# A change to a kernel

A Trainium2 kernel in Tile. Each change is traced through the code before it is run; then its result is given, and at the end why.

## The inputs

From the reference program:

~~~python
D_MODEL = 1024
BATCH = 1
SEQ = 1024
DEPTH = 1
DEC_BATCH = 1
DEC_SEQ = 2048
PAST_LEN = 128
GRID_W = 64
NA_HEADS = 8
NA_HEAD_DIM = 64
NA_WIDTH = NA_HEADS * NA_HEAD_DIM
WIN_R = 8
WIN_C = 16
Q_BLOCK_C = 16
K_BLOCK_C = 32
DN_HEADS = 4
DN_HEAD_DIM = 128
DN_WIDTH = DN_HEADS * DN_HEAD_DIM
CONV_K = 5
CHUNK = 64
N_DIR = 2
EPS = 1e-6
PROJ_SIZES = (3 * NA_WIDTH, NA_WIDTH, 3 * DN_WIDTH, DN_WIDTH, N_DIR * DN_HEADS, N_DIR * DN_HEADS, D_MODEL, D_MODEL)
D_IN = 3 * NA_WIDTH + NA_WIDTH + 3 * DN_WIDTH + DN_WIDTH + 2 * N_DIR * DN_HEADS + 2 * D_MODEL
kernel_name = "hybrid_natten_gdn_encoder"
_drawn_inputs = setup_inputs
def setup_inputs(seed: int = 0) -> dict:
    key = jax.random.key(seed)
    ks = jax.random.split(key, 14)
    nrm = jax.random.normal
    x_prompt = nrm(ks[0], (BATCH, SEQ, D_MODEL), jnp.float32)
    x_sample = nrm(ks[1], (DEC_BATCH, DEC_SEQ, D_MODEL), jnp.float32)
    norm_g = 1.0 + 0.02 * nrm(ks[2], (DEPTH, D_MODEL), jnp.float32)
    w_in = nrm(ks[3], (DEPTH, D_MODEL, D_IN), jnp.float32) * D_MODEL ** -0.5
    attn_q_norm_g = 1.0 + 0.02 * nrm(ks[4], (DEPTH, NA_HEAD_DIM), jnp.float32)
    attn_k_norm_g = 1.0 + 0.02 * nrm(ks[5], (DEPTH, NA_HEAD_DIM), jnp.float32)
    attn_rpb = 0.02 * nrm(ks[6], (DEPTH, NA_HEADS, 2 * WIN_R - 1, 2 * WIN_C - 1), jnp.float32)
    dn_conv_w = nrm(ks[7], (DEPTH, CONV_K, 3 * DN_WIDTH), jnp.float32) * CONV_K ** -0.5
    dn_a_log = jnp.log(jax.random.uniform(ks[8], (DEPTH, N_DIR, DN_HEADS), jnp.float32, minval=1.0, maxval=16.0))
    dt = jnp.exp(jax.random.uniform(ks[9], (DEPTH, N_DIR, DN_HEADS), jnp.float32,
                                    minval=math.log(1e-3), maxval=math.log(1e-1)))
    dn_dt_bias = dt + jnp.log(-jnp.expm1(-dt))
    dn_norm_g = 1.0 + 0.02 * nrm(ks[10], (DEPTH, DN_HEAD_DIM), jnp.float32)
    w_branch_a = nrm(ks[11], (DEPTH, NA_WIDTH, D_MODEL), jnp.float32) * NA_WIDTH ** -0.5
    w_branch_b = nrm(ks[12], (DEPTH, DN_WIDTH, D_MODEL), jnp.float32) * DN_WIDTH ** -0.5
    w_out = nrm(ks[13], (DEPTH, D_MODEL, D_MODEL), jnp.float32) * D_MODEL ** -0.5
    return {"x_prompt": x_prompt, "x_sample": x_sample, "norm_g": norm_g, "w_in": w_in,
            "attn_q_norm_g": attn_q_norm_g, "attn_k_norm_g": attn_k_norm_g, "attn_rpb": attn_rpb,
            "dn_conv_w": dn_conv_w, "dn_a_log": dn_a_log, "dn_dt_bias": dn_dt_bias, "dn_norm_g": dn_norm_g,
            "w_branch_a": w_branch_a, "w_branch_b": w_branch_b, "w_out": w_out}
def setup_inputs(seed=0):
    import zlib
    import numpy as np
    out = dict(_drawn_inputs(seed))
    spreads = {}
    factors = {'norm_g': 5.43,
     'attn_q_norm_g': 8.0,
     'attn_k_norm_g': 8.0,
     'attn_rpb': 112.337,
     'dn_norm_g': 23.926}
    for name, (base, spread) in spreads.items():
        noise = np.random.default_rng([zlib.crc32(name.encode()), seed]).standard_normal(out[name].shape)
        drawn = base * np.exp(spread * noise) if base else spread * noise
        out[name] = __import__('jax').numpy.asarray(drawn.astype(out[name].dtype))
    for name, factor in factors.items():
        out[name] = (out[name] * factor).astype(out[name].dtype)
    return out
~~~

## The kernel

This version passes the check below. Parts that the changes do not touch are left out, as marked.

~~~python
from contextlib import ExitStack
import numpy as np
import concourse.bass as bass
import concourse.tile as tile
from concourse import bass_isa, mybir
F32 = mybir.dt.float32
F16 = mybir.dt.float16
BF16 = mybir.dt.bfloat16
I32 = mybir.dt.int32
AF = mybir.ActivationFunctionType
ALU = mybir.AluOpType
AX = mybir.AxisListType
PSUM = bass.MemoryType.PSUM
DRAM = bass.MemoryType.DRAM
MUL, ADD, SUB, MAX, MIN = ALU.mult, ALU.add, ALU.subtract, ALU.max, ALU.min
D = 1024
# ... lines 17 to 19 left out
BLK = 512
NB = 6
# ... lines 22 to 34 left out
def emit(nc, tc, x_prompt, x_sample, norm_g, w_in, attn_q_norm_g, attn_k_norm_g, attn_rpb, dn_conv_w, dn_a_log,
         dn_dt_bias, dn_norm_g, w_branch_a, w_branch_b, w_out, cst, y_prompt, y_sample):
    class Pinned:
# ... lines 38 to 41 left out
        def __getattr__(self, name):
            f = getattr(self.eng, name)
            def call(*a, **k):
# ... lines 45 to 52 left out
                if self.on:
                    if self.last is not None:
                        tc.add_manual_dep(i.ins, self.last.ins.name,
# ... lines 56 to 60 left out
    V, S, G, T, SY = (Pinned(e) for e in (nc.vector, nc.scalar, nc.gpsimd, nc.tensor, nc.sync))
    win = w_in[0]
    def pool(name, bufs=1, side=None, space=None):
        kw = {}
        if space is not None:
            kw["space"] = space
        if side is not None:
            kw["side"] = side
        p = tc.tile_pool(name=name, bufs=bufs, **kw)
        return p, p.__enter__()
    def close(p):
        p.__exit__(None, None, None)
# ... lines 73 to 85 left out
    def allmax(sm, m2, m, ps):
        n = m.shape[1]
        for a in range(0, n, ps[2]):
            c = min(ps[2], n - a)
            pm = ps[0].tile([128, ps[2], 128], F32, name="pm", tag=ps[1])
# ... lines 91 to 96 left out
        S.activation(hi, st, AF.Identity, scale=s)
        V.scalar_tensor_tensor(lo, in0=st, scalar=s, in1=hi, op0=MUL, op1=SUB)
    def gemm(ps, whi, wlo, hh, hl, kt=8, c0=0, c1=128, t0=0, t1=512):
# ... lines 100 to 103 left out
    HB = BLK // 2
    hdr = [dr.tile([128, 2, 2, 8, HB], F16, name=f"hdr{b}") for b in range(NB)]
    obd = [dr.tile([512, BLK], F32, name=f"obd{b}") for b in range(NB)]
    zad = [dr.tile([512, BLK], F32, name=f"zad{b}") for b in range(NB)]
    szd = [dr.tile([512, BLK], F32, name=f"szd{b}") for b in range(NB)]
    gtd = [dr.tile([16, 128, HB], F32, name=f"gtd{i}") for i in range(2 * NB)]
# ... lines 110 to 122 left out
    def deltanet():
        SLOTS, UNITS, MOST, FIRST, LAST = 7, 34.0, 3000, (0, 4), (3, 5)
        sm = opn("sm", bufs=4)
# ... lines 126 to 128 left out
        wk = opn("wk", bufs=2)
# ... lines 130 to 135 left out
        sn = 0
        later, mids, ends_ = {}, [], []
        gens = {c: [] for c in "SOIFHW"}
        def at(n, f, *a):
            later.setdefault(sn + n, []).append((f, a))
# ... lines 141 to 146 left out
        def advance(cs, most=None):
# ... lines 148 to 227 left out
        def load_x(g):
            xt = slot.tile([128, D], F32, name="xt", tag="IT")
# ... lines 230 to 259 left out
        def rows():
            def group(g):
                if x2:
                    xt, rs = x2.pop(0)
                else:
                    xt = load_x(g)
# ... lines 266 to 277 left out
        def rows_h():
            for n in range(1, 12):
# ... lines 280 to 283 left out
                for i in range(2):
                    while not ahead:
                        yield
                    g, xt = ahead.pop(0)
# ... lines 288 to 295 left out
        def factors(a, b, ts):
            n = b - a
            m3 = sm.tile([128, 3, 8], F32, name="wma", bufs=2)
            m, m2, p = (m3[:, i] for i in range(3))
# ... lines 300 to 302 left out
            for c in range(0, n, 4):
                pm = ps_tr.tile([128, 4, 128], F32, name="pm", tag="tr")
# ... lines 305 to 333 left out
            st = wk.tile([128, n, src.shape[1]], F32, name="wst", tag="xt", bufs=2)
# ... lines 335 to 358 left out
            t.st = slot.tile([128, 8, 128], F32, name="wst", tag=tag)
# ... lines 360 to 410 left out
        def weights(k):
# ... lines 412 to 418 left out
            for p in range(1, 5):
# ... lines 420 to 432 left out
                if p < 4:
                    for s in streams[4:]:
                        for _ in range(2):
                            if extra:
                                i, src = extra.pop(0)
# ... lines 438 to 452 left out
            m2 = sm.tile([128, 2], F32, name="am2", bufs=1)
# ... lines 454 to 456 left out
            m2 = sm.tile([128, 3], F32, name="am3", bufs=1)
# ... lines 458 to 460 left out
            for j, c in enumerate((QA, KA, VA)):
# ... lines 462 to 464 left out
                sts = [staged(win[:, c:c + 128], i) for i in range(2)]
# ... lines 466 to 476 left out
                t = ps_mm.tile([128, 2, HB], F32, name="pp", tag="mm")
# ... lines 478 to 500 left out
        def evacuate(t, n, pp):
# ... lines 502 to 511 left out
            th = wk.tile([128, HB], F32, name="thz", bufs=3)
# ... lines 513 to 524 left out
        def raw_tables(n, hj):
            pb = halfbank()[:, 0:32].rearrange("p (a b) -> p a b", a=2)
            for c in range(2):
                cs = slice(128 * c, 128 * c + 128)
# ... lines 529 to 538 left out
        def products():
            work, nxt, tabled = [], 0, 0
            while work or nxt < 60:
# ... lines 542 to 569 left out
                else:
                    t = x[0]
                    pp = halfbank()
# ... lines 573 to 585 left out
        def tables(u):
            be, al = ba[:, :, 0:8], ba[:, :, 8:16]
            def tl(name, bufs=3):
                return wk.tile([128, 8, 8], F32, name=name, bufs=bufs)
# ... lines 590 to 629 left out
            pr = ps_tr.tile([128, 128], F32, name="pr", tag="tr")
# ... lines 631 to 642 left out
        class Conv:
# ... lines 644 to 655 left out
            def silu(self):
                th = self.rv(0)
# ... lines 658 to 660 left out
        def operands(h, b):
# ... lines 662 to 679 left out
            done = lambda i: end(convdone.add, (6 * h + b, i))
# ... lines 681 to 785 left out
        def inverse(h, it):
# ... lines 787 to 789 left out
            X = wk.tile([128, 1056], F32, name="X", bufs=1)
            U = wk.tile([128, 1024], F32, name="YT", bufs=1)
            W = wk.tile([128, 704], F32, name="Yo", bufs=1)
            Xr, Ur = (t[:, 0:1024].rearrange("p (r k) -> p r k", r=32) for t in (X, U))
            for par in range(2):
                q = 64 * par
                SY.dma_start(X[q:q + 32, 0:1024], ed[0].rearrange("c b r k -> (c b) (r k)"))
# ... lines 797 to 801 left out
            V.memset(X[:, 0:1024:33], 1.0)
# ... lines 803 to 813 left out
            Xb = X.rearrange("p (b r) -> p b r", b=4)
            def mulsum(out, x, y, n):
                t = tmp[:, 0:n[0] * n[1] * n[2]].rearrange("p (a b c) -> p a b c", a=n[0], b=n[1])
                V.tensor_tensor(t, x, y, op=MUL)
                V.tensor_reduce(out, t, axis=AX.X, op=ADD)
# ... lines 819 to 823 left out
            for h2 in range(2):
                S.activation(A16[:, 8 * h2:8 * h2 + 8, 8 * h2:8 * h2 + 8], GD[:, h2], AF.Copy)
                for q in range(2):
                    ps, cs = slice(64 * q, 64 * q + 64), slice(8 + 4 * h2, 12 + 4 * h2)
                    S.activation(Y[ps, cs, 16 + 8 * h2:24 + 8 * h2], GD[ps, 2 + h2, q::2, :], AF.Copy)
# ... lines 829 to 841 left out
            for n, (c0, nc_, nk) in enumerate(((0, 4, 8), (4, 2, 16), (6, 2, 16))):
# ... lines 843 to 846 left out
            for n, (c0, nc_, i0) in enumerate(((0, 8, 8), (0, 4, 0), (4, 4, 0))):
# ... lines 848 to 858 left out
            RR = wk.tile([128, 2, 512], F32, name="RR", tag="X", bufs=1)
# ... lines 860 to 864 left out
            parts = []
            for order in ((0, 0), (1, 1)), ((0, 1), (1, 0)):
                l = []
                for bi, d in order:
# ... lines 869 to 875 left out
                    l.append(u)
                parts.append(l)
            for l in parts:
# ... lines 879 to 925 left out
            for l in parts:
                Z = wk.tile([128, 4, 32], F32, name="Z", bufs=1)
# ... lines 928 to 933 left out
                Z2 = wk.tile([128, 4, 64], F32, name="Z2", bufs=1)
# ... lines 935 to 942 left out
        def chain(h, prompt, d):
            blocks = [4, 5] if prompt else [0, 1, 2, 3]
            if d:
                blocks.reverse()
            cs = [(b, c) for b in blocks for c in (range(4) if d == 0 else range(3, -1, -1))]
            e, key = 4 * d + h, (prompt, d)
            for n, (b, c) in enumerate(cs):
                while (h, b // 2) not in invdone:
# ... lines 951 to 954 left out
                P, IT = o.P[:, d], o.IT[:, d]
                first_chunk, last_chunk, first_visit = n == 0, n == len(cs) - 1, d == o.d0
                while not first_visit and not o.seen[o.d0] & 1 << c:
# ... lines 958 to 960 left out
                t = wk.tile([128, 128], F32, name="t", bufs=3)
                if not first_chunk:
# ... lines 963 to 965 left out
                    V.scalar_tensor_tensor(t, in0=pk[:, 0], scalar=col(tb.egc), in1=o.V[:, c, :], op0=MUL, op1=SUB)
# ... lines 967 to 970 left out
                if not last_chunk:
                    vn2 = wk.tile([128, 128], F32, name="vn2", bufs=3)
                    S.activation(vn2, pk[:, 0], AF.Identity, scale=col(tb.nbeg))
                vn = wk.tile([128, 128], F32, name="vn", bufs=3)
# ... lines 975 to 981 left out
                if first_chunk:
                    SS[key] = wk.tile([128, 128], F32, name=f"S{int(prompt)}{d}", bufs=1)
                    V.tensor_copy(SS[key], pk[:, 2])
                elif not last_chunk:
                    V.scalar_tensor_tensor(S0, in0=S0, scalar=col(tb.egl), in1=pk[:, 2], op0=MUL, op1=ADD)
                if not first_chunk and not first_visit:
                    V.scalar_tensor_tensor(M, in0=pk[:, 1], scalar=col(tb.egc), in1=M, op0=MUL, op1=ADD)
                if first_chunk and first_visit:
                    V.tensor_copy(M, pk[:, 3])
                else:
                    V.tensor_tensor(M, M, pk[:, 3], op=ADD)
# ... lines 993 to 997 left out
        def finish(o):
            M = o.P[:, o.d0]
            ss = sm.tile([128, 4], F32, name="ssf", bufs=2)
# ... lines 1001 to 1004 left out
            a = sm.tile([128, 4], F32, name="af", bufs=4)
            G.tensor_tensor(a, ss, o.rq, op=MUL)
            G.tensor_tensor(a, a, o.rq, op=MUL)
            G.tensor_scalar(a, a, 1.0 / 128, EPS, op0=MUL, op1=ADD)
# ... lines 1009 to 1020 left out
            SY.dma_start(obd[o.b][128 * o.h:128 * o.h + 128, :], ot)
# ... lines 1022 to 1026 left out
        def launch():
            l = todo["half"]
            if l and rel.get(l[0] - 2, sn) < sn:
                n = l.pop(0)
# ... lines 1031 to 1033 left out
                at(2, halves.__setitem__, n, t)
            l = todo["op"]
            if l and len(live) < SLOTS and len(gens["H"]) + len(ahead) + len(live) < 6 + (len(rel) > 11) and opstage[0] and nraw.get(l[0], 0) == (6 if l[0][1] in LAST else 9) and \
# ... lines 1037 to 1039 left out
                go("O", operands(*l.pop(0)))
            l = todo["inv"]
            if l and not invbusy[0] and opdone.get((l[0][0], 2 * l[0][1] + 1), sn) < sn:
                invbusy[0] = True
                go("I", inverse(*l.pop(0)))
            l = todo["sc"]
            if n_bias and len(rel) > 24:
                go("W", bias_table())
                n_bias.clear()
            if l and chains[0] < 3 and (l[0][0], 2 if l[0][1] else l[0][2]) in invdone:
                chains[0] += 1
                go("S", chain(*l.pop(0)))
# ... lines 1052 to 1062 left out
        V.tensor_reduce(gm, grow, axis=AX.X, op=MAX, apply_absolute_value=True)
        pow2(gm, pg, gs, 0)
        rs = [rms(xt) for xt in xs]
# ... lines 1066 to 1069 left out
        next(f)
        next(f)
# ... lines 1072 to 1075 left out
        pts.append(transposed(xs[1], t0[0], 128))
        low_part(pts[1], *t0, 128)
        sg = small()
        next(sg)
# ... lines 1080 to 1082 left out
        x2 = [(xt, rms(xt)) for xt in x2]
# ... lines 1084 to 1086 left out
        filler = products()
        prologue.clear()
        def rest():
# ... lines 1090 to 1097 left out
            next(sg, 0)
# ... lines 1099 to 1106 left out
        while 59 not in rel or any(todo.values()) or any(gens.values()) or later:
            step_slot()
        for e in (T, V, S, G, SY):
            e.pin(False)
        while stk:
            close(stk.pop())
    deltanet()
    oad = [dr.tile([512, BLK], F32, name=f"oad{b}") for b in range(NB)]
# ... lines 1115 to 1126 stand in the diff
    NPS = [2, 2, 2, 1]
# ... lines 1128 to 1135 stand in the diff
        G.memset(bt, NEG)
        for ri in range(8):
            if rt == 0:
                rs = max(ri - 4, 0)
                k0, dr0 = rs, rs - ri + 7
            elif rt == 1:
                k0, dr0 = ri, 3
            else:
                k0 = min(ri, 4)
                dr0 = k0 - 4 - ri + 7
            src = ud.rearrange("(t i) r k -> i t (r k)", t=3)[:, :, 32 * (15 * h + dr0):32 * (15 * h + dr0 + 8)]
            SY.dma_start(bt[16 * ri:16 * ri + 16, :, 32 * k0:32 * k0 + 256], src)
        return bt
    row0 = (0, 8, 16, 24, 32, 40)
    anchors = {}
    def pair(hp_):
        w = K()
        w.hp, w.rt, w.q, w.k, w.sq = hp_, None, {}, {}, []
        w.hi, w.lo = (nw.tile([128, 3, 8, 128], F16, name=f"w{n}", tag=f"w{n}") for n in ("hi", "lo"))
        w.vd = dr.tile([48, 64, 256], F16, name=f"vd{hp_}")
        w.p = [None] * 3
        return w
    def pair_scales(w, V):
        fs = []
        for j in range(3):
            fs.append(sm.tile([128, 1], F32, name=f"fn{j}", bufs=2))
            V.tensor_scalar(fs[j], w.p[j], pg, 2.0 ** -3, op0=MUL, op1=MUL)
        w.frow = sm.tile([128, 2, 4], F32, name="frow", bufs=2)
        for j in range(4):
            V.tensor_copy(w.frow[:, 1, j:j + 1], fs[j // 2])
        V.scalar_tensor_tensor(w.frow[:, 0, :], in0=w.frow[:, 1, :], scalar=1.0 / 64, in1=w.frow[:, 1, :], op0=MUL, op1=MUL)
        w.fo = sm.tile([128, 1], F32, name="fo", bufs=3)
# ... lines 1168 to 1174 stand in the diff
                at(1, "dve", biggest, st)
            else:
                at(1, "act", high, st, s)
        def biggest(st):
            m = sm.tile([128, 1], F32, name="wm")
            VP.tensor_reduce(m, st.rearrange("p k c -> p (k c)"), axis=AX.X, op=MAX, apply_absolute_value=True)
            at(0, "pe", spread, st, m)
        def spread(st, m):
            pm = ps_Q.tile([128, 128], F32, name="pm", tag="Q")
            TP.transpose(pm, m.to_broadcast([128, 128]), ident)
            at(0, "dve2", scale, st, pm)
        def scale(st, pm):
            m2 = sm.tile([128, 1], F32, name="wm2")
            VP.tensor_reduce(m2, pm, axis=AX.X, op=MAX)
            ps = sm.tile([128, 2], F32, name="wps", bufs=8)
            pow2(m2, ps[:, 0:1], ps[:, 1:2], 14, VP)
            done(ps[:, 0:1])
            at(1, "act", high, st, ps[:, 1:2])
        def high(st, s):
            SP.activation(hi, st, AF.Identity, scale=s)
            at(0, "dve2", low, st, s)
        def low(st, s):
            VP.scalar_tensor_tensor(lo, in0=st, scalar=s, in1=hi, op0=MUL, op1=SUB)
        at(n, "dma", load)
    def next_pair(w):
        def done(j):
            def f(p):
                w.p[j] = p
                if j == 2:
                    pair_scales(w, VP)
            return f
        for j, c in enumerate((QA, KA, VA)):
            load_weights(XS[j], win[:, c + 128 * w.hp:c + 128 * w.hp + 128], w.hi[:, j], w.lo[:, j], done(j))
    TP, VP, SP = Pinned(T, PIN & 1), Pinned(V, PIN & 2), Pinned(S, PIN & 4)
    def proj_mm(w, b, t):
        hh, hl = H[b]
        ts = slice(128 * t, 128 * t + 128)
        pp = ps_mm.tile([128, 384], F32, name="ppn", tag="mm")
        for k in range(8):
            TP.matmul(pp, hh[:, k, ts], w.hi[:, :, k, :], start=(k == 0), stop=False)
            yield
            TP.matmul(pp, hh[:, k, ts], w.lo[:, :, k, :], start=False, stop=False)
            yield
            TP.matmul(pp, hl[:, k, ts], w.hi[:, :, k, :], start=False, stop=(k == 7))
# ... lines 1219 to 1229 stand in the diff
            ss = sm.tile([128, 4], F32, name="ssn")
            VP.tensor_reduce(ss, sq, axis=AX.X, op=ADD)
            G.tensor_tensor(ss, ss, w.frow[:, 0, :], op=MUL)
            G.tensor_scalar(ss, ss, 1.0, EPS, op0=MUL, op1=ADD)
            rpow(ss, ss, mhalf, 4)
            G.tensor_tensor(ss, ss, w.frow[:, 1, :], op=MUL)
            r0 = row0[b] + 2 * t
            anchors[b] = anchors["last"] = SY.dma_start(w.vd[r0:r0 + 2].rearrange("r c e -> (r c) e"), vt.rearrange("p a b -> p (a b)"))
            scale(ss)
        def scale(ss):
            G.tensor_tensor(sq, qs[:, 0:256].rearrange("p (a b) -> p a b", a=4),
                            ss[:, :, None].to_broadcast([128, 4, 64]), op=MUL)
            w.sq.append(sq.rearrange("p a b -> p (a b)"))
            if t % 2:
                at(1, "pe", proj_tr, w, b, t // 2)
        at(0, "dve1", norm)
    def proj_tr(w, b, t2):
        pt = ps_Q.tile([128, 2, 256], F32, name="pqk", tag="Q")
        for j in range(2):
            x = w.sq.pop(0)
            TP.transpose(pt[:, 0].rearrange("p (b r c) -> p r b c", b=4, r=4)[:, 2 * j:2 * j + 2], x[:, 0:128], ident)
            TP.transpose(pt[:, 1, 128 * j:128 * j + 128], x[:, 128:256], ident)
        if t2 == 0:
            w.q[b] = tuple(nk.tile([128, BLK], F16, name=n, bufs=5) for n in ("qh", "ql"))
        sq = 0 if b < 4 else 1
        if sq not in w.k:
            w.k[sq] = tuple(nk.tile([128, (2048, 1024)[sq]], F16, name=f"{n}{sq}", bufs=(1, 2)[sq]) for n in ("kh", "kl"))
        qh, ql = w.q[b]
        kh, kl = w.k[sq]
        qv = lambda t: t.rearrange("p (b r) -> p b r", b=4)[:, :, 64 * t2:64 * t2 + 64]
        pq_ = pt[:, 0].rearrange("p (b r) -> p b r", b=4)
        bs = slice(BLK * (b - 4 * sq) + 256 * t2, BLK * (b - 4 * sq) + 256 * t2 + 256)
# ... lines 1262 to 1264 left out
        def low():
            VP.scalar_tensor_tensor(qv(ql), in0=pq_, scalar=gg, in1=qv(qh), op0=MUL, op1=SUB)
            VP.tensor_tensor(kl[:, bs], pt[:, 1], kh[:, bs], op=SUB)
            nonlocal done
            done += 1
        at(0, "act2", high)
        at(0, "dve2", low)
# ... lines 1272 to 1276 left out
    def unit_scores(u):
# ... lines 1278 to 1282 left out
        if cb == 0:
            w.Os = wk.tile([128, 4, 128], F32, name="Os")
# ... lines 1285 to 1287 left out
        pS = [ps_S.tile([128, 512], F32, name="pS", tag="S") for _ in range(2)]
        for n, (a, c) in enumerate(((0, 0), (0, 1), (1, 0))):
            for hd in range(2):
                hs = slice(64 * hd, 64 * hd + 64)
                TP.matmul(pS[hd][:, 0:N], qg[a][hs, 128 * cb:128 * cb + 128],
                          kg[c][hs, u.kr - rows0:u.kr - rows0 + u.nr, u.kc:u.kc + 32], start=(n == 0), stop=(n == 2))
        u.Sb = [wk.tile([128, 512], F32, name="Sb", bufs=SBB) for _ in range(2)]
        mx = sm.tile([128, 2], F32, name="mx")
        for hd in range(2):
            VP.tensor_tensor_reduce(out=u.Sb[hd][:, 0:N], in0=pS[hd][:, 0:N], in1=w.bts[hd][:, (0, 1, 1, 2)[cb], :], scale=1.0,
                                    scalar=-3e38, op0=ADD, op1=MAX, accum_out=mx[:, hd:hd + 1])
        u.nm = sm.tile([128, 2], F32, name="nm")
        VP.tensor_tensor(u.nm, mx, npq.to_broadcast([128, 2]), op=MUL)
    def unit_exp(u):
        N = 32 * u.nr
        u.sme = sm.tile([128, 2], F32, name="sme", bufs=4)
# ... lines 1304 to 1306 left out
    def unit_transpose(u, hd):
        w, N = u.w, 32 * u.nr
        if hd == 0:
            u.vw = wk.tile([128, 4, 256], F16, name="vw")
            for j in range(u.nr // 4):
                SY.dma_start(u.vw[:, j, :], w.vd[u.kr + 4 * j:u.kr + 4 * j + 4, u.kc:u.kc + 32, :])
            u.ph = [wk.tile([128, 512], F16, name="ph", bufs=PHB) for _ in range(2)]
            u.pl = [wk.tile([128, 512], F16, name="pl", bufs=PHB) for _ in range(2)]
            u.pT = [None, None]
        u.pT[hd] = pT = ps_T.tile([128, 512], F32, name="pT", tag="T")
        for j in range(u.nr // 4):
            TP.transpose(pT[:, 128 * j:128 * j + 128], u.Sb[hd][:, 128 * j:128 * j + 128], ident)
        SP.activation(u.ph[hd][:, 0:N], pT[:, 0:N], AF.Copy)
    def unit_low(u, hd):
        N = 32 * u.nr
        VP.tensor_tensor(u.pl[hd][:, 0:N], u.pT[hd][:, 0:N], u.ph[hd][:, 0:N], op=SUB)
        if hd:
            u.rs = sm.tile([128, 2], F32, name="rsn")
            VP.reciprocal(u.rs, u.sme)
    def unit_values(u):
        u.po = po = ps_O.tile([128, 2, 2, 64], F32, name="pon", tag="o")
        nch = u.nr // 4
        for hd in range(2):
            for j in range(nch):
                js = slice(128 * j, 128 * j + 128)
                vv = u.vw[:, j, :].rearrange("p (a h e) -> p a h e", a=2, h=2)[:, :, hd, :]
                TP.matmul(po[:, hd], u.ph[hd][:, js], vv, start=(j == 0), stop=False)
                TP.matmul(po[:, hd, 0], u.pl[hd][:, js], vv[:, 0], start=False, stop=(j == nch - 1))
    def unit_out(u):
        os = u.Os[:, u.cb].rearrange("p (h e) -> p h e", h=2)
        for hd in range(2):
            SP.activation(os[:, hd], u.po[:, hd, 1], AF.Identity, scale=u.rs[:, hd:hd + 1])
    def unit_sum(u):
        os = u.Os[:, u.cb].rearrange("p (h e) -> p h e", h=2)
# ... lines 1341 to 1347 stand in the diff
        ot = wk.tile([128, BLK], F32, name="otn", bufs=OTB)
        SY.dma_start(ot, dst(zad))
        def gate():
            VP.scalar_tensor_tensor(ot, in0=pO, scalar=u.w.fo, in1=ot, op0=MUL, op1=MUL)
            SY.dma_start(dst(oad), ot)
        at(0, "dve2", gate)
    def branch_weights(n):
        for e in range(8):
            if e % 2 == 0:
                y = h1.tile([128, 2, 2, 2, 4, 128], F16, name=f"y{e}", tag="h", bufs=4)
# ... lines 1358 to 1364 left out
    for b in (4, 5, 0, 1, 2, 3):
        H[b] = [(h1 if b > 3 else hr).tile([128, 8, BLK], F16, name=f"r{n}{b}", tag="h", bufs=4 if b > 3 else 8)
# ... lines 1367 to 1372 left out
    for i, t in enumerate((w.hi, w.lo)):
        SY.dma_start(t.rearrange("p j k c -> p (j k c)"), wt0[:, 3072 * i:3072 * i + 3072])
    w.p = [abp[:, 4 + j:5 + j] for j in range(3)]
    pair_scales(w, V)
    load_H(4)
    load_H(5)
    order = [8, 9, 0, 1, 2, 3, 4, 5, 6, 7, 10, 11]
    L11, L12, L22, S1, S2, S3, S4 = range(7)
    R11, R21, R22, T1, T3, T4, T2 = range(7)
# ... lines 1382 to 1403 stand in the diff
            pow2(m2, c.pp, s, 14, VP)
            for j in range(2):
                SP.activation(c.o[j][0], x[:, j], AF.Identity, scale=s)
            yield
            for j in range(2):
                VP.scalar_tensor_tensor(c.o[j][1], in0=x[:, j], scalar=s, in1=c.o[j][0], op0=MUL, op1=SUB)
            yield
        c.steps = steps()
        return c
    def parts(hi, lo, src, s):
        SP.activation(hi, src, AF.Identity, scale=s)
        VP.scalar_tensor_tensor(lo, in0=src, scalar=s, in1=hi, op0=MUL, op1=SUB)
# ... lines 1416 to 1465 stand in the diff
            ps = ps_o.tile([128, 512], F32, name="po_", tag="o")
            for p in range(4):
                (mh, ml), (wh, wl) = c.m[p], wo[p]
                TP.matmul(ps, mh[:, l], wh[:, r], start=p == 0, stop=False)
                TP.matmul(ps, mh[:, l], wl[:, r], start=False, stop=False)
                TP.matmul(ps, ml[:, l], wh[:, r], start=False, stop=p == 3)
            return ps
        def plus(x, ps):
            VP.scalar_tensor_tensor(x, in0=ps, scalar=fo, in1=x, op0=MUL, op1=ADD)
# ... lines 1475 to 1481 stand in the diff
        plus(u, product(S2, T2))
        add(x12, u)
        yield
        plus(u, product(S3, T3))
        add(x22, u)
        add(x21, u)
        yield
# ... lines 1489 to 1491 left out
        yield
        plus(x11, product(L12, R21))
        yield
        plus(x12, product(S4, R22))
        SY.dma_start(ys[rows[0], :], xt[0].rearrange("p a b -> p (a b)"))
        yield
        plus(x21, product(L22, T4))
# ... lines 1499 to 1510 stand in the diff
        later.setdefault((sn + n, eng), []).append((f, a))
    def run(eng):
        for f, a in later.pop((sn, eng), ()):
            f(*a)
    def work(n, mm):
        for _ in range(n):
            next(mm, None)
    def slot(mm):
        nonlocal sn
        run("dma")
        if units and units[0][0] <= sn:
            unit_bias(units[0][1])
        work(PW[0], mm)
        out = None
        if C:
            out = C.pop(0)
            unit_values(out)
            unit_out(out)
        work(PW[1], mm)
        run("act")
        run("dve")
        t = B.pop(0)[1] if B and B[0][0] <= sn else None
        if out:
            unit_sum(out)
        for hd in range(2):
# ... lines 1536 to 1538 left out
            work(PW[2 + hd], mm)
        if t:
            C.append(t)
        run("dve1")
        post()
        for u in E:
            unit_exp(u)
        E.clear()
# ... lines 1547 to 1549 left out
        work(PW[4], mm)
        if units and units[0][0] <= sn:
            u = units.pop(0)[1]
            unit_scores(u)
            E.append(u)
            B.append((sn + 2, u))
        run("act2")
        run("dve2")
        post()
# ... lines 1559 to 1564 stand in the diff
        if hp_ < 3:
            nxt = pair(hp_ + 1)
            next_pair(nxt)
# ... lines 1568 to 1573 stand in the diff
                work(1, mm)
            if hp_ == 0 and b in (4, 5, 0, 1):
                with tc.issue_after(anchors[b].ins):
                    load_H((2, 3, None, None, 0, 1)[b])
            for a in ats:
                for cb in range(4):
# ... lines 1580 to 1598 stand in the diff
        close(stk.pop())
    pw = opn("pw")
# ... lines 1601 to 1607 stand in the diff
    so4 = sm.tile([128, 1], F32, name="so4", bufs=1)
# ... lines 1609 to 1621 stand in the diff
            hi, lo = (w[:, :, 256 * (i % 2):256 * (i % 2) + 256] for w in wo[i // 2])
            parts(hi[:, 0:3], lo[:, 0:3], st[:, 1:4], so4)
            G.tensor_tensor(st[:, 0], st[:, 0], st[:, 1], op=SUB)
            G.tensor_tensor(st[:, 3], st[:, 3], st[:, 0], op=SUB)
            G.tensor_tensor(st[:, 2], st[:, 2], st[:, 3], op=SUB)
# ... lines 1627 to 1646 stand in the diff
        if n < 11:
            run_merged(merged(cs_[n + 1], wkm if n % 2 == 0 else nwm), ow)
        for _ in ow:
            pass
        if n < 10:
            cs_.append(chunk(order[n + 2]))
        ps = cs_[n + 2].steps if n < 10 else iter(())
# ... lines 1654 to 1665 stand in the diff
    close(p_cp)
    close(p_dr)
_INS = ["x_prompt", "x_sample", "norm_g", "w_in", "attn_q_norm_g", "attn_k_norm_g", "attn_rpb", "dn_conv_w", "dn_a_log",
        "dn_dt_bias", "dn_norm_g", "w_branch_a", "w_branch_b", "w_out"]
_OUTS = [("y_prompt", (1, 1024, 1024)), ("y_sample", (1, 2048, 1024))]
def kernel(**inputs):
    import concourse.bacc as bacc
# ... lines 1673 to 1676 left out
    aps = {n[3:]: nc.dram_tensor(n, a.shape, mybir.dt.from_np(a.dtype), kind="ExternalInput").ap()
           for n, a in arrays.items()}
    for n, shape in _OUTS:
        aps[n] = nc.dram_tensor(f"out_{n}", shape, F32, kind="ExternalOutput").ap()
# ... lines 1681 to 1683 left out
    return tuple(r.results[0][f"out_{n}"] for n, _ in _OUTS)
~~~

## The check

Each version is built for the chip and then run in the instruction-level simulator with its race detector on. The run must end, and the outputs must be finite and agree with the reference within bounds. A version can fail by a data race, a semaphore race, a deadlock, NaN or inf, wrong values, a read of memory that it has not written, or a refusal by the build. The simulator fills memory that was never written with NaN and refuses most reads of bytes that still belong to an earlier tile. Tile gives a tile its slot at its first write; tiles of one tag take their slots in the order in which the code first writes them, while other ready work may be reordered; a deadlock over slots is found when the kernel is built.

## Change 1, to the kernel above

~~~diff
--- before.py
+++ after.py
@@ -1115,12 +1115,15 @@
     TB = 256
     PIN, LA, SBB, PHB, SQB, QSB, OTB = 7, 2, 4, 2, 3, 2, 1
     PW = [3, 4, 4, 3, 3, 7]
+    PT = [2, 3, 3, 2, 2, 4]
     BTB = 3
     XB = 3
     XS = [5, 9, 13]
+    p_pc, pcn = pool("pcn", side="right")
     p_nw, nw = pool("nw", side="right", bufs=2)
     p_h1, h1 = pool("h1", side="right")
     p_hr, hr = pool("hr", side="right")
+    p_ne, ne = pool("ne", side="right", bufs=2)
     nk = opn("nk", bufs=2)
     wk = opn("nwk", bufs=2)
     sm = opn("nsm", bufs=4)
@@ -1128,8 +1131,8 @@
     ps_S = opn("n_S", bufs=NPS[1], space=PSUM)
     ps_T = opn("n_T", bufs=NPS[2], space=PSUM)
     ps_O = opn("n_O", bufs=NPS[3], space=PSUM)
+    p_Q, ps_Q = pool("n_Q", bufs=1, side="right", space=PSUM)
     p_mm, ps_mm = pool("n_mm", bufs=NPS[0], side="right", space=PSUM)
-    p_Q, ps_Q = pool("n_Q", bufs=1, side="right", space=PSUM)
     def bias_tile(h, rt):
         nr = 16 if rt == 1 else 12
         bt = wk.tile([128, 3, nr * 32], F32, name="bt", tag="bt", bufs=BTB)
@@ -1168,7 +1171,7 @@
         V.tensor_tensor(w.fo, fs[2], zf[:, 4 + w.hp:5 + w.hp], op=MUL)
     def load_weights(n, src, hi, lo, done, s=None):
         def load():
-            st = wk.tile([128, src.shape[0] // 128, src.shape[1]], F32, name="wst", tag="xt", bufs=XB)
+            st = ne.tile([128, src.shape[0] // 128, src.shape[1]], F32, name="wst", tag="xt", bufs=XB)
             with tc.issue_after(anchors["last"].ins):
                 SY.dma_start(st, src.rearrange("(k p) c -> p k c", p=128))
             if s is None:
@@ -1219,11 +1222,11 @@
             yield
         at(0, "act", proj_parts, w, b, t, pp)
     def proj_parts(w, b, t, pp):
-        qs = wk.tile([128, 384], F32, name="qs", bufs=QSB)
+        qs = ne.tile([128, 384], F32, name="qs", bufs=QSB)
         SP.activation(qs, pp, AF.Copy, scale=2.0 ** -20)
-        sq = wk.tile([128, 4, 64], F32, name="sqn", bufs=SQB)
+        sq = ne.tile([128, 4, 64], F32, name="sqn", bufs=SQB)
         SP.activation(sq.rearrange("p a b -> p (a b)"), qs[:, 0:256], AF.Square)
-        vt = wk.tile([128, 2, 128], F16, name="vt")
+        vt = ne.tile([128, 2, 128], F16, name="vt")
         SP.activation(vt[:, 0], qs[:, 256:384], AF.Copy)
         G.tensor_tensor(vt[:, 1], qs[:, 256:384], vt[:, 0], op=SUB)
         def norm():
@@ -1341,7 +1344,7 @@
         for hd in range(2):
             VP.scalar_tensor_tensor(os[:, hd], in0=u.po[:, hd, 0], scalar=u.rs[:, hd:hd + 1], in1=os[:, hd], op0=MUL, op1=ADD)
     def block_out(u):
-        pO = ps_Q.tile([128, BLK], F32, name="pO", tag="Q") if p_g is None else ps_O.tile([128, BLK], F32, name="pO", tag="o")
+        pO = ps_Q.tile([128, BLK], F32, name="pO", tag="Q")
         for cb in range(4):
             TP.transpose(pO.rearrange("p (r c) -> p r c", c=64)[:, :, 16 * cb:16 * cb + 16], u.Os[:, cb], ident)
         dst = lambda d: d[u.b][128 * u.w.hp:128 * u.w.hp + 128, :]
@@ -1382,22 +1385,24 @@
     def chunk(i):
         c = K()
         c.i, cs = i, slice(TB * (i % 2), TB * (i % 2) + TB)
-        c.th = [pr.tile([128, 8, TB], F32, name="th", bufs=4) for j in range(2)]
-        c.pp = pr.tile([128, 1], F32, name="opp", bufs=4)
-        op = pr.tile([128, 2, 2, 4, TB], F16, name="op", bufs=2)
-        c.o = [(op[:, j, 0], op[:, j, 1]) for j in range(2)]
+        c.pp = pcn.tile([128, 1], F32, name="opp", bufs=4)
+        def big(name, *shape):
+            return hr.tile([128, *shape], F16 if name == "op" else F32, name=name, tag="h", bufs=8)
         def steps():
-            x = pr.tile([128, 3, 4, TB], F32, name="x", bufs=1)
-            for t, d in enumerate((oad, obd, szd)):
-                SY.dma_start(x[:, t], d[i // 2].rearrange("(k p) t -> p k t", p=128)[:, :, cs])
-            for j in range(2):
-                SY.dma_start(c.th[j], gtd[i].rearrange("(e j) p t -> j p e t", j=2)[j])
-            G.tensor_tensor(x[:, 1], x[:, 1], x[:, 2], op=MUL)
-            yield
-            m, m2, s = (pr.tile([128, 1], F32, name=n, bufs=2) for n in ("om", "om2", "osp"))
-            VP.tensor_reduce(m, x[:, 0:2].rearrange("p a k t -> p (a k t)"), axis=AX.X, op=MAX, apply_absolute_value=True)
-            yield
-            pm = ps_g.tile([128, 128], F32, name="pm", tag="g")
+            x, z = big("x", 2, 4, TB), big("z", 4, TB)
+            c.th = [big(f"th{h}", 4, 2, TB) for h in range(2)]
+            op = big("op", 2, 2, 4, TB)
+            c.o = [(op[:, j, 0], op[:, j, 1]) for j in range(2)]
+            for t, d in ((x[:, 0], oad), (x[:, 1], obd), (z, szd)):
+                SY.dma_start(t, d[i // 2].rearrange("(k p) t -> p k t", p=128)[:, :, cs])
+            for h in range(2):
+                SY.dma_start(c.th[h].rearrange("p e j t -> p (e j) t"), gtd[i][8 * h:8 * h + 8].rearrange("e p t -> p e t"))
+            G.tensor_tensor(x[:, 1], x[:, 1], z, op=MUL)
+            yield
+            m, m2, s = (pcn.tile([128, 1], F32, name=n, bufs=2) for n in ("om", "om2", "osp"))
+            VP.tensor_reduce(m, x.rearrange("p a k t -> p (a k t)"), axis=AX.X, op=MAX, apply_absolute_value=True)
+            yield
+            pm = ps_Q.tile([128, 128], F32, name="pm", tag="Q")
             TP.transpose(pm, m.to_broadcast([128, 128]), ident)
             yield
             VP.tensor_reduce(m2, pm, axis=AX.X, op=MAX)
@@ -1416,50 +1421,51 @@
     def merged(c, m):
         c.m = []
         for p in range(4):
-            us = [c.th[j][:, 2 * p:2 * p + 2] for j in range(2)]
+            th = c.th[p // 2][:, 2 * (p % 2):2 * (p % 2) + 2]
             for e in range(2):
+                y = ps_g.tile([128, 2, TB], F32, name="py_", tag="g")
                 for j in range(2):
-                    y = ps_g.tile([128, TB], F32, name="py_", tag="g")
                     (wh, wl), (oh, ol) = wy[2 * p + e, j], c.o[j]
                     for k in range(4):
-                        TP.matmul(y, wh[:, k], oh[:, k], start=(k == 0), stop=False)
+                        TP.matmul(y[:, j], wh[:, k], oh[:, k], start=(k == 0), stop=False)
                         yield
-                        TP.matmul(y, wh[:, k], ol[:, k], start=False, stop=False)
+                        TP.matmul(y[:, j], wh[:, k], ol[:, k], start=False, stop=False)
                         yield
-                        TP.matmul(y, wl[:, k], oh[:, k], start=False, stop=(k == 3))
+                        TP.matmul(y[:, j], wl[:, k], oh[:, k], start=False, stop=(k == 3))
                         yield
-                    posts.append((gated, us[j][:, e], y))
+                posts.append((gated, th[:, e], y))
+            posts.append((blocks, c, m, p, th[:, :, 0], th[:, :, 1]))
+    posts, due, splits = [], [], []
+    def gated(th, y):
+        VP.scalar_tensor_tensor(th, in0=th, scalar=1.0, in1=y, op0=ADD, op1=MUL)
+    def blocks(c, m, p, u, v):
+        G.tensor_tensor(u, u, v, op=ADD)
+        l, q = (x.rearrange("p a (b t) -> p a b t", b=2) for x in (u, v))
+        G.tensor_tensor(q[:, 0, 0], l[:, 0, 1], l[:, 1, 1], op=ADD)
+        G.tensor_tensor(q[:, 1, 0], l[:, 0, 0], l[:, 0, 1], op=SUB)
+        G.tensor_tensor(q[:, 0, 1], q[:, 0, 0], l[:, 0, 0], op=SUB)
+        G.tensor_tensor(q[:, 1, 1], l[:, 1, 0], q[:, 0, 1], op=SUB)
+        splits.append((c, m, p, l, q))
+    def post():
+        for f, *x in due:
+            f(*x)
+        due[:] = posts
+        posts.clear()
+    def split():
+        while splits:
+            c, m, p, l, q = splits.pop(0)
             t = m(p)
             c.m.append((t[:, 0], t[:, 1]))
-            posts.append((blocks, t, *us))
-    posts, splits = [], []
-    def gated(th, y):
-        VP.scalar_tensor_tensor(th, in0=th, scalar=1.0, in1=y, op0=ADD, op1=MUL)
-    def blocks(t, u, v):
-        G.tensor_tensor(u, u, v, op=ADD)
-        l = u.rearrange("p a (b t) -> p a b t", b=2)
-        q = v.rearrange("p a (b t) -> p (a b) t", b=2)
-        G.tensor_tensor(q[:, 0], l[:, 0, 1], l[:, 1, 1], op=ADD)
-        G.tensor_tensor(q[:, 2], l[:, 0, 0], l[:, 0, 1], op=SUB)
-        G.tensor_tensor(q[:, 1], q[:, 0], l[:, 0, 0], op=SUB)
-        G.tensor_tensor(q[:, 3], l[:, 1, 0], q[:, 1], op=SUB)
-        splits.append((t, l, q))
-    def post():
-        while len(posts) > 1:
-            f, *x = posts.pop(0)
-            f(*x)
-    def split():
-        if splits:
-            t, l, q = splits.pop(0)
             for d, x in ((slice(0, 2), l[:, :, 0]), (slice(2, 3), l[:, 1:2, 1]), (slice(3, 7), q)):
-                parts(t[:, 0, d], t[:, 1, d], x, 2.0 ** -28)
+                x_ = t[:, :, d] if len(x.shape) == 3 else t[:, :, d].rearrange("p i (a b) t -> p i a b t", a=2)
+                parts(x_[:, 0], x_[:, 1], x, 2.0 ** -28)
     def output(c):
         i = c.i
         xs, ys, t0 = (x_sample[0], y_sample[0], TB * i) if i < 8 else (x_prompt[0], y_prompt[0], TB * (i - 8))
         rows = [slice(t0 + 128 * t, t0 + 128 * t + 128) for t in range(2)]
-        fo = sm.tile([128, 1], F32, name="ofo")
+        fo = pcn.tile([128, 1], F32, name="ofo", bufs=2)
         VP.tensor_tensor(fo, c.pp, fab, op=MUL)
-        xt = [wk.tile([128, 2, 512], F32, name="xo", tag="xt", bufs=XB) for t in range(2)]
+        xt = [ws.tile([128, 2, 512], F32, name="xo", tag="st", bufs=4) for t in range(2)]
         for t in range(2):
             SY.dma_start(xt[t].rearrange("p a b -> p (a b)"), xs[rows[t], :])
         def product(l, r):
@@ -1475,7 +1481,7 @@
         def add(x, u):
             G.tensor_tensor(x, x, u, op=ADD)
         x11, x12, x21, x22 = (xt[t][:, n] for t in range(2) for n in range(2))
-        u = pr.tile([128, 512], F32, name="u", bufs=2)
+        u = ws.tile([128, 2, 512], F32, name="u", tag="st", bufs=4)[:, 0]
         SP.activation(u, product(L11, R11), AF.Identity, scale=fo)
         add(x11, u)
         yield
@@ -1499,12 +1505,18 @@
         SY.dma_start(ys[rows[1], :], xt[1].rearrange("p a b -> p (a b)"))
         yield
     def early():
-        nonlocal ps_g, p_g, pr, p_pr
-        for p in (p_Q, p_mm, p_hr):
-            close(p)
-        p_pr, pr = pool("pr", side="right")
-        p_g, ps_g = pool("p_g", bufs=3, side="right", space=PSUM)
-    ps_g = p_g = pr = p_pr = None
+        nonlocal ws, p_ws
+        close(p_ne)
+        p_ws, ws = pool("ws", side="right")
+        sts.extend(load_out(i) for i in range(4))
+    def load_out(i):
+        p, n = divmod(i, 2)
+        st = ws.tile([128, 4, 256], F32, name="wst", tag="st", bufs=4)
+        for j, (k, c) in enumerate(((0, 1), (0, 0), (1, 0), (1, 1))):
+            SY.dma_start(st[:, j], w_out[0][256 * p + 128 * k:256 * p + 128 * k + 128, 512 * c + 256 * n:512 * c + 256 * n + 256])
+        return st
+    ws = p_ws = None
+    sts = []
     units, B, C, E, sn, done = [], [], [], [], 0, 0
     later = {}
     def at(n, eng, f, *a):
@@ -1559,6 +1571,16 @@
         split()
         work(PW[5], mm)
         sn += 1
+    cs_ = []
+    nwm = lambda p: nw.tile([128, 2, 7, 128], F16, name="mm", tag=("whi", "wlo")[p % 2], bufs=2)
+    wkm = lambda p: wk.tile([128, 2, 7, 128], F16, name="mm", bufs=4)
+    def begin(i, ns):
+        cs_.append(chunk(i))
+        def load():
+            with tc.issue_after(anchors["last"].ins):
+                next(cs_[-1].steps)
+        for n, e, f in zip(ns, ("dma", "dve", "pe", "dve2", "dve2"), (load, *[next] * 4)):
+            at(n, e, f, *() if f is load else (cs_[-1].steps,))
     for hp_ in range(4):
         if hp_:
             w = nxt
@@ -1568,6 +1590,8 @@
         for b, ats in ((4, ()), (5, (4,)), (0, ()), (1, (0,)), (2, (1,)), (3, (2, 3, 5))):
             if hp_ == 3 and b == 0:
                 branch_weights(0)
+            if hp_ == 3 and b == 3:
+                begin(order[0], (0, 2, 2, 2, 3))
             for t in range(4):
                 mm = proj_mm(w, b, t)
                 slot(mm)
@@ -1580,19 +1604,17 @@
                     u = K()
                     u.w, u.b, u.cb = w, a, cb
                     units.append((sn + LA, u))
-    cs_, filler = [], iter(())
-    nwm = lambda p: nw.tile([128, 2, 7, 128], F16, name="mm", tag=("whi", "wlo")[p % 2], bufs=2)
-    wkm = lambda p: wk.tile([128, 2, 7, 128], F16, name="mm", bufs=4)
+    close(p_mm)
+    p_g, ps_g = pool("p_g", bufs=2, side="right", space=PSUM)
+    begin(order[1], (1, 6, 6, 6, 7))
+    filler = iter(())
+    n = 0
+    PW = PT
     while units or B or C or later:
-        if p_g is None and done == 48:
+        if ws is None and done == 48:
             early()
-            for i in order[:2]:
-                cs_.append(chunk(i))
-                n = 4 * len(cs_) - 4
-                for d, e in ((0, "dma"), (2, "dve2"), (3, "pe"), (3, "dve2"), (4, "dve2")):
-                    at(n + d, e, next, cs_[-1].steps)
-            start = sn + 5
-        if cs_ and sn == start:
+        n += 1
+        if n == 2:
             filler = merged(cs_[0], nwm)
         slot(filler)
     while stk:
@@ -1601,7 +1623,6 @@
     wk = opn("pwk", bufs=2)
     sm = opn("psm", bufs=4)
     ps_o = opn("p_o", bufs=5, space=PSUM)
-    XB = 4
     fab = sm.tile([128, 1], F32, name="fab", bufs=1)
     VP.tensor_tensor(fab, pab, po_, op=MUL)
     VP.tensor_scalar_mul(fab, fab, 2.0 ** (-1 + 28 + 2 - 42))
@@ -1609,13 +1630,6 @@
     VP.tensor_scalar_mul(so4, so_, 0.25)
     wo = [[pw.tile([128, 7, 512], F16, name=f"wo{n}{p}") for n in "hl"] for p in range(4)]
     def out_weights():
-        def load(i):
-            p, n = divmod(i, 2)
-            st = wk.tile([128, 4, 256], F32, name="wst", tag="xt", bufs=XB)
-            for j, (k, c) in enumerate(((0, 1), (0, 0), (1, 0), (1, 1))):
-                SY.dma_start(st[:, j], w_out[0][256 * p + 128 * k:256 * p + 128 * k + 128, 512 * c + 256 * n:512 * c + 256 * n + 256])
-            return st
-        sts = [load(i) for i in range(XB)]
         old = None
         for i in range(8):
             st = sts[i]
@@ -1627,20 +1641,19 @@
             G.tensor_tensor(st[:, 1], st[:, 3], st[:, 1], op=SUB)
             if old:
                 parts(*old, so4)
-            if i + XB - 1 < 8 and i:
-                sts.append(load(i + XB - 1))
+                if len(sts) < 8:
+                    sts.append(load_out(len(sts)))
             old = hi[:, 3:7], lo[:, 3:7], st
             yield
         parts(*old, so4)
         yield
     def run_merged(g, other=iter(())):
-        for n, _ in enumerate(g):
-            if n % 12 == 11:
+        for n, _ in enumerate(g, 1):
+            if n % 24 == 0:
                 post()
-            if n % 48 == 35:
+                next(other, None)
+            if n % 48 == 36:
                 split()
-            if n % 24 == 23:
-                next(other, None)
     ow = out_weights()
     run_merged(filler, ow)
     for n in range(12):
@@ -1654,12 +1667,10 @@
         for k, _ in enumerate(output(cs_[n])):
             post()
             if k == 1:
-                posts.append((lambda: None,))
-                post()
                 split()
             if k in (0, 1, 3, 4, 5):
                 next(ps, None)
-    for p in (p_g, p_pr, p_h1, p_nw):
+    for p in (p_g, p_Q, p_ws, p_hr, p_h1, p_nw, p_pc):
         close(p)
     while stk:
         close(stk.pop())
~~~

### Trace

1. The hunks, in order.
 - Pool setup: adds `PT`; opens `pcn` below `nw` and `ne` above `hr`, on the right side. `ps_Q` now opens before `ps_mm`.
 - `load_weights` and `proj_parts`: `wst`, `qs`, `sqn` and `vt` move from `wk` to `ne`.
 - `block_out`: `pO` always uses `ps_Q`, tag Q, one buffer.
 - `chunk`: x, z, th0, th1 and op take tag "h" of `hr` (8 slots); the small tiles move to `pcn`.
 - `merged`/`post`/`split`: `py_` holds both j, posts are delayed by one call, and `c.m` is filled in `split`.
 - `output`: `xo` and `u` move to `ws`, tag "st", 4 slots.
 - `early` closes `p_ne`, opens `ws` and loads `w_out`. `begin` starts chunks. `p_mm` closes after the pair loop and `p_g` opens with 2 buffers.
 - `out_weights`, `run_merged` and the final closes follow suit.

2. Pool nesting. Right SBUF is pcn, nw, h1, hr, ne; `ne` is the top when `early` closes it, and `ws` takes its place. The final closes are `p_g, p_Q, p_ws, p_hr, p_h1, p_nw, p_pc`, last in first out on each memory. PSUM: mm 2 + S 2 + T 2 + O 1 + Q 1 = 8 banks, then g 2 + S 2 + T 2 + O 1 + Q 1 = 8, then `ps_o` 5 + g 2 + Q 1 = 8. The limit of 8 is met.

3. Space. `ne` is 3·4096 + 2·1536 + 3·1024 + 2·512 = 19456 B, all of it moved out of `wk`; `ws` is 4·4096 = 16384 B. The "h" tiles are x 8192, z 4096, each th 4·2·256·4 = 8192 and op 2·2·4·256·2 = 8192, all within the 8192 B of an H tile. Growth in the pair phase is only the [128,1] tiles of `pcn`. The total cannot be formed, but growth is small.

4. Rotation of "h". The H tiles are first written in the order H0, H1, H2, H3, two each, by `load_H((2, 3, None, None, 0, 1)[b])`. Chunk 0 starts at `hp_ == 3 and b == 3` and takes five slots: H0, H1 and one of H2, whose projections were issued for b ≤ 2. Chunk 1 takes one H2 slot, two H3 slots, and chunk 0's x and z. Of those, x is last read by its fifth step, at slot offset 3 of b=3, and z by its first. Later, chunk n+2 takes chunk n's th0, th1, op and chunk n+1's x, z. `merged(n+1)` is already issued and x is no longer read, so no cycle over slots forms.

5. Does chunk 0 read `oad[4]` before it is written? The four units of block 4 enter after b=5. The scores run at +2 to +5, the last leaves `B` at +7 and `unit_values` runs at +8. The chunk load is at +12, so `gate`'s DMA is traced earlier, and Tile tracks the DRAM dependency.

6. Could tag Q (one buffer) close a cycle? `begin` registers the V reader ahead of time. A `pO` written on TensorE before `pm`, but read on V after `pm`'s reduce, would deadlock. Let s be the first slot of b=2. Chunk 0's `pm` is at s+6. Block 0's last unit scores at s+5 and its values come at s+8. The second `begin` is called at s+8 with pe at +6, so s+14; the last units have their values at s+12, s+16, s+20 and s+24. `proj_tr` is registered one slot ahead, behind `begin`'s entry, and its own V reads come behind too. The exact slot of `block_out` is in left-out lines; around the values it does not meet s+14 or s+6.

7. Is `pp` read after its pool is closed? `PW` sums to 24 and `proj_mm` yields 24 times, so the 25th `next`, in `work(1, mm)`, registers `proj_parts` after `sn += 1`. For the last t of pair 3, `close(p_mm)` and the opening of `p_g` come first; then `SP.activation(qs, pp, ...)` is traced in the following slot. The first write into `p_g` is by `filler = merged(...)`, made at `n == 2`, one slot later than that read. Releases are generated after tracing, per tile, on all accessors, so `py_` waits for the read if the space is handed over by those releases. Whether the builder refuses an access traced after the close is not shown; this stays as a risk.

8. `merged` indices. Old: `us[j][:, e]` is gtd row 2(2p+e)+j. New: 8(p//2) + 2(2(p%2)+e) + j = 4p + 2e + j, the same. One `py_` is 2·256·4 = 2048 B, one bank. The j=0 group ends before j=1 starts. By the Trainium skill's PSUM page, the second start clears bits and not data, so the finished half stays intact.

9. `blocks`: old q[0], q[2], q[1], q[3] are the new q[0,0], q[1,0], q[0,1], q[1,1], with the same operand order, and u is summed before v is overwritten. In `split`, q has shape [128,2,2,128] and `x_` is split to match. That is three free dims.

10. `post` delay against two `py_` buffers. In `run_merged` gated0 is appended at step 25, made due at 48 and issued at 72, while y2's first matmul is at 49. Does that deadlock? gated0 needs only y0 and th. The V instructions before it are `out_weights` parts and older splits, none reading y2, so it can be scheduled while TensorE waits. y7 needs gated5, issued at step 192, before any `output` instruction on V. The next chunk's first y needs gated6, issued at k=0. In the slot phase two posts fall in every 16 steps, so gated k is issued before y(k+2). The suspicion costs time only.

11. Is `c.m` complete before `output(c)`? For chunk n+1, blocks3 is issued at k=1 of `output(cs_[n])`, and `split` follows with `while splits`. Chunk 0 takes 192 steps at 16 per slot, 12 slots from slot 2; the loop runs about 16, and later posts flush it. All four entries exist, in order of p. Nwm and wkm alternate, so the target tiles were released by the output before last.

12. `ws` order. Four `load_out` tiles exist; at i=1 `parts(*old)` frees st0 and tile 4 is loaded, at i=4 tile 7. `sts[i]` is always loaded first. `for _ in ow: pass` finishes before `output` takes tag "st", which uses three of the four slots. At `done == 48` every `ne` tile's last reader has been traced: `sq` is transposed before `low` counts, and no `wst` is pending by then.

13. Weighing. Slots, banks, indices and delayed posts all close. The riskiest new access is the read of the last `pp` after `close(p_mm)`. It is closed by `if n == 2: filler = merged(cs_[0], nwm)`, which keeps the first `py_` write behind the read, provided that the builder accepts the late read. The forecast is a pass.

Verdict before the run: it passes the check (chance of passing: 72 in 100).

### Result

The version produced NaN or inf.

~~~text
NonfiniteError: oad4_23050 has 32768 nan elements, 25%
~~~

## Trying a fix

The read covers 512 × 256 = 131072 elements: chunk 8's half of `oad[4]`. 32768 NaN are its 128 rows of pair 3, so the load is traced before that pair's `gate` store. Step 5 starts block 4's scores at +2, but twelve units of blocks 2, 3 and 5 are still queued from pair 2. In slots of pair 3 those score at 2 to 13, block 4 at 14 to 17; the last leaves `B` at 19 and has its values at 20. `begin(order[0], (0, 2, 2, 2, 3))` puts the load at 20, where `run("dma")` comes before `run("dve2")`, which likely holds `gate`. The load must come one slot later. Its `pm` must stay at 22: `proj_tr` takes tag Q at 21, 23 and 25, `pO` likely at 20 and 24. The second `begin` loads at 25, late enough.

~~~diff
--- before.py
+++ after.py
@@ -1592,5 +1592,5 @@
                 branch_weights(0)
             if hp_ == 3 and b == 3:
-                begin(order[0], (0, 2, 2, 2, 3))
+                begin(order[0], (1, 2, 2, 2, 3))
             for t in range(4):
                 mm = proj_mm(w, b, t)
~~~

The load moves to slot 21, after the store that `gate` traces at 20, so Tile sees all four row groups written and makes the load wait. The maximum at 22, `pm` at 22 and the low parts at 23 keep their slots, ahead of `filler` at 25, and no space changes. The open points are the left-out call of `block_out`, likely in the slot of the values, and the late read of `pp`, which the first fault may have hidden. Chance of passing: 80 in 100.

The patched version passed the check.

The pass confirms that the load at slot 20 was too early; the patched version was not run on a chip. It cures the fault and gives up one slot between load and reduction. "Its `pm` must stay at 22" is too strong: slot 26 also avoids `proj_tr` and the likely `pO` slots, if the later steps and `n == 2` move too. The call of `block_out` stands in left-out lines; the two runs only place pair 3's store of block 4 after the load of slot 20 and before that of slot 21. The slots of `pO` stay likely, and no run tested a collision on tag Q.

## Why change 1 failed

Tile orders accesses as they are traced, so a load traced before the store gets no wait for it. The load then read rows that no store had written, which the simulator fills with NaN. Before the change `chunk` was called only after `done == 48`, when block 4's `gate` had been traced. A chip would be harmed: the load would fetch old DRAM bytes (not run).

The trace in hindsight. Step 5 asked the right question and answered it wrongly: "The scores run at +2 to +5, the last leaves `B` at +7 and `unit_values` runs at +8." It assumed an empty `units` list after block 5. Counted from the same slot, the scores run at +6 to +9 and the last values at +12, which is the load's slot, and `run("dma")` precedes the values there. Step 6 even spaced the last blocks' values four slots apart, so the one-per-slot queue was known but not applied to the carry-over. "Tile tracks the DRAM dependency" helps the load only where the store is traced earlier. Step 13 named the late read of `pp` as the riskiest access; the patched version keeps that order of `close(p_mm)` and passes. The riskiest new access was the early read of `oad[4]`.

To carry over. When a change starts a consumer of a tile, in DRAM or on chip, earlier in a software-pipelined loop, count the producer's slots with the queue carried over from the previous outer trip, and compare the positions within the shared slot. Tile cannot order a read behind a write that is traced later.
